# Two-layer conditioned trunk with grouped attention, gated linear attention and feed-forward blocks

A Trainium2 kernel in Tile, and a series of changes to it. Each change is traced through the code, then its result is given.

The kernel keeps the activations of 256 tokens in SBUF as eight [128, 256] slices of `x_all` and streams weights through `wraw`, splitting most into a rounded high part and a remainder so that `mm3` can form a product from three matmuls. Layer 0 loops over eight head pairs: projections, scores into four PSUM banks, a softmax with its maximum subtracted, transposes of the probabilities, and the weighted sum of values; layer 1 uses gated linear attention, and each layer has a feed-forward part. The modulation terms come from `ada_chunk`, which computes the first chunk by matmul and the others by a multiply and reduce on VectorE. PSUM banks belong to three tags, `p` with 2 slots, `s` with 4 and `t` with 2, and a bank is reused once its last reader has finished. Data dependencies are tracked automatically, while `behind` adds ordering edges among instructions of one engine.

## The inputs

The reference program's inputs, by name, type and shape:

~~~text
x: float32 [1, 256, 1024]
c: float32 [1, 1024]
w_in_a: float32 [1, 1024, 9216]
w_out_a: float32 [1, 1024, 1024]
rel_bias: float32 [32, 48]
w_in_b: float32 [1, 1024, 3088]
w_gate_b: float32 [1, 16, 512]
b_gate_b: float32 [1, 512]
gnorm_b: float32 [1, 256]
w_out_b: float32 [1, 1024, 1024]
norm_mix: float32 [2, 1024]
norm_ffn: float32 [2, 1024]
w_ada: float32 [2, 1024, 6144]
b_ada: float32 [2, 6144]
w_up: float32 [2, 1024, 5632]
conv_w: float32 [2, 3, 5632]
conv_b: float32 [2, 5632]
w_down: float32 [2, 2816, 1024]
norm_final: float32 [1024]
~~~

## The kernel

This version passes the check below. Parts that the changes do not touch are left out, as marked.

~~~python
import math
from contextlib import ExitStack, contextmanager
import numpy as np
import concourse.bass as bass
import concourse.tile as tile
from concourse import mybir
from concourse.masks import make_identity
from concourse._compat import with_exitstack
F32 = mybir.dt.float32
EXP_LN = "natural_log_exp_and_others"
F32R = mybir.dt.float32r
U32 = mybir.dt.uint32
AF = mybir.ActivationFunctionType
ALU = mybir.AluOpType
P = 128
D = 1024
T = 256
KT = D // P
E = 64
NPAIR = 8
NG = 3
FF = 2816
NFF = FF // P
NH_B = 4
CH = 64
EPS = 1e-6
NEG = -1e30
CONFIGS = ((128, 1), (512, 4), (2048, 16))
N_BUCKETS = 32
MAX_DISTANCE = 2048
ROWS = ((0, 512), (2, 128), (1, 128))
NROW = 768
KEYS = T + 2 * CH
C_BADA = 0
C_NMIX = C_BADA + 96
C_NFFN = C_NMIX + 16
C_NFIN = C_NFFN + 16
C_BG = C_NFIN + 8
C_GN = C_BG + 4
C_CW = C_GN + 2
C_CB = C_CW + 2 * 3 * 44
C_END = C_CB + 2 * 44
ADA_ORDER = [x for kt in range(KT) for x in ((0, kt), (1, kt))]
# ... lines 44 to 47 left out
def trunk(ctx: ExitStack, tc: tile.TileContext, I, out):
    nc = tc.nc
    PSUM = bass.MemoryType.PSUM
    const = ctx.enter_context(tc.tile_pool(name="const", bufs=1))
    state = ctx.enter_context(tc.tile_pool(name="state", bufs=1))
    wraw = ctx.enter_context(tc.tile_pool(name="wraw", bufs=4))
    wspl = ctx.enter_context(tc.tile_pool(name="wspl", bufs=3))
    tmp = ctx.enter_context(tc.tile_pool(name="tmp", bufs=3))
    psum = ctx.enter_context(tc.tile_pool(name="psum", bufs=2, space=PSUM))
    dram = ctx.enter_context(tc.tile_pool(name="dram", bufs=1, space=bass.MemoryType.DRAM))
    cycle = iter("pstspsts" * 1000)
    def bank(name="ps", tag=None):
        tag = tag or next(cycle)
        return psum.tile([P, 512], F32, tag=tag, name=name, bufs={"p": 2, "s": 4, "t": 2}[tag])
    mm = nc.tensor.matmul
    def exp_ln_after(last):
        with tc.issue_after(last.ins):
            nc.scalar.preload_act_table_set(EXP_LN)
    c_row = wspl.tile([P, 2048], F32, tag="whi", name="c_row")
    nc.scalar.dma_start(c_row[:1, :D], I["c"])
    c_col = const.tile([P, 2 * KT], F32, name="c_col")
    nc.scalar.dma_start(c_col, I["c_col"])
    x_all = state.tile([P, KT, T], F32, name="x_all")
    x = [x_all[:, kt, :] for kt in range(KT)]
    for i in range(2):
        nc.sync.dma_start(x_all[:, 4 * i : 4 * i + 4, :], I["xR"][:, 4 * i : 4 * i + 4, :])
    small = const.tile([P, C_END], F32, name="small")
    nc.scalar.dma_start(small[:, :C_CW], I["small"][:, :C_CW])
    tab = const.tile([33, 48], F32, name="tab")
    nc.scalar.dma_start(tab[:32, :], I["rel_bias"])
    nc.vector.memset(tab[32:33, :], 1.0)
    oh = wspl.tile([P, 2048], F32, tag="whi", name="oh")
    nc.scalar.dma_start(oh[:33, :NROW], I["onehot"])
    def col(at):
        return small[:, at : at + 1]
    ones_d = const.tile([P, P], F32, name="ones_d")
    nc.vector.memset(ones_d, 1.0 / D)
    eps = const.tile([P, 1], F32, name="eps")
    nc.vector.memset(eps, EPS)
    ident = const.tile([P, P], F32, name="ident")
    make_identity(nc, ident)
    one_b = const.tile([P, 32], F32, name="one_b")
    def scale_terms(sub):
        at = C_BADA + 24 * sub + 8
        b = small[:, at : at + 96].rearrange("p (l k) -> p l k", l=2)[:, :, 0:KT]
        g = small[:, (C_NMIX, C_NFFN)[sub] :][:, 0:16].rearrange("p (l k) -> p l k", l=2)
        return nc.vector.scalar_tensor_tensor(one_b[:, 16 * sub : 16 * sub + 16].rearrange("p (l k) -> p l k", l=2), b, 1.0, g,
                                              op0=ALU.add, op1=ALU.mult)
    def keep_warm(n):
        ps = bank("warm")
        for i in range(n):
            mm(ps[:, :P], ones_d, ones_d, start=True, stop=True)
    keep_warm(4)
    c_bc = const.tile([P, D], F32, name="c_bc")
    for n in range(2):
        ps = bank("cb", "t")
        last_c = mm(ps, ones_d[:1, :], c_row[:1, 512 * n : 512 * n + 512], start=True, stop=True)
        silu = nc.scalar.activation(c_bc[:, 512 * n : 512 * n + 512], ps, AF.Silu, scale=float(D))
    silu_c = const.tile([P, 2 * KT], F32, name="silu_c")
    silu = nc.scalar.activation(silu_c, c_col, AF.Silu)
    mod = {}
    def ada_chunk(l, n, dmas=1):
        raw = wraw.tile([P, 2048], F32, tag="raw", name="ada_raw")
        for i in range(dmas):
            c = slice(2048 * i // dmas, 2048 * (i + 1) // dmas)
            nc.sync.dma_start(raw[:, c], I["w_ada"][l, n][:, c])
        if (l, n) == (0, 0):
            ps = bank("mod", "p")
            for i in range(2 * KT):
                mm(ps[:, 2 * (i % 2) : 2 * (i % 2) + 2], raw[:, P * i : P * i + P], silu_c[:, i // 2 * 2 : i // 2 * 2 + 2],
                   start=(i == 0), stop=(i == 2 * KT - 1))
        for s in range(2):
            piece, kt = ADA_ORDER[2 * n + s]
            if (l, n) == (0, 0):
                dot = ps[:, 2 * s : 2 * s + 1]
            else:
                dot = tmp.tile([P, 1], F32, tag="dot", name="dot", bufs=4)
                w = raw[:, D * s : D * s + D]
                nc.vector.tensor_tensor_reduce(
                    w, w, c_bc, op0=ALU.mult, op1=ALU.add, scale=1.0, scalar=0.0, accum_out=dot,
                )
            m = state.tile([P, 1], F32, tag=f"mod{l}{piece}{kt}", name="mod")
            b = col(C_BADA + 48 * l + 8 * piece + kt)
            if piece in (1, 4):
                g = col((C_NMIX if piece == 1 else C_NFFN) + 8 * l + kt)
                b1 = (16 if piece == 4 else 0) + 8 * l + kt
                last = nc.scalar.activation(m, dot, AF.Identity, scale=g, bias=one_b[:, b1 : b1 + 1])
            else:
                last = nc.scalar.activation(m, dot, AF.Identity, bias=b)
            mod[l, piece, kt] = m
        return last
    last_load, copied, last_lo = [None], [None], [None]
    def split(src, n, dmas=1, after=((), ()), late=(), low=()):
        raw = wraw.tile([P, 2048], F32, tag="raw", name="raw")
        for i in range(dmas):
            c = slice(n * i // dmas, n * (i + 1) // dmas)
            last_load[0] = nc.sync.dma_start(raw[:, c], src[:, c])
        hi = wspl.tile([P, 2048], F32R, tag="whi", name="whi")
        lo = wspl.tile([P, 2048], F32R, tag="wlo", name="wlo")
        for i in range(0, n, n // 2):
            c = slice(i, i + n // 2)
            with behind(*after[i > 0]):
                copied[0] = nc.scalar.copy(hi[:, c], raw[:, c])
        for i in range(0, n, n // 2):
            c = slice(i, i + n // 2)
            with behind(*(late if i else low)):
                last_lo[0] = nc.vector.tensor_tensor(lo[:, c], raw[:, c], hi[:, c].bitcast(F32), op=ALU.subtract)
        return hi, lo
    def mm3(ps, a, b, start, stop):
        mm(ps, a[0], b[0], start=start, stop=False)
        mm(ps, a[0], b[1], start=False, stop=False)
        return mm(ps, a[1], b[0], start=False, stop=stop)
    def hpart(name, dt, n=KT):
        return [state.tile([P, T], dt, tag=f"{name}{k}", name=name) for k in range(n)]
    norm_ops = []
    def rstd_of(squares, n=D, tag=None):
        ps = bank("ms", tag)
        for i, sq in enumerate(squares):
            a = mm(ps[:, :T], ones_d, sq, start=(i == 0), stop=(i == len(squares) - 1))
        ln = tmp.tile([P, T], F32, tag="ln", name="ln", bufs=2)
        nc.scalar.activation(ln, ps[:, :T], AF.Ln, bias=eps[:, 0:1], scale=D / n)
        r = tmp.tile([P, T], F32, tag="rstd", name="rstd", bufs=2)
        norm_ops[:] = a, nc.scalar.activation(r, ln, AF.Exp, scale=-0.5)
        return r
    sums = {}
    def add_square(kt):
        sq = tmp.tile([P, T], F32, tag="sq", name="sq")
        i = nc.scalar.activation(sq, x[kt], AF.Square)
        def add(part, other):
            acc = tmp.tile([P, T], F32, tag="sqacc", name="sqacc")
            last_sum[:] = [(nc.gpsimd if kt < 3 else nc.vector).tensor_tensor(acc, sums[part], other, op=ALU.add)]
            sums[part] = acc
        part = 2 if kt < 3 else kt // 7
        if kt in (0, 3, 7):
            sums[part] = sq
        else:
            add(part, sq)
        if kt == 5:
            add(0, sums[2])
            sixth[1:] = last_sum
        if kt < 6:
            squared[0] = i
    def shift(pool, columns):
        pad = pool.tile([P, columns], F32, tag=f"pad{len(pads)}", name="pad")
        pads.append(pad)
# ... lines 193 to 196 left out
    def by_residue(ap):
        return ap.rearrange("p (i r) -> p r i", r=4)
    def in_order(ap):
        return ap.rearrange("p (r i) -> p i r", r=4)
    def grouped(ap):
        return ap.rearrange("p (r i) -> p r i", r=4)
    def as_tokens(ap):
        return ap.rearrange("p (i r) -> p i r", r=4)
# ... lines 205 to 207 left out
    def behind(*those):
        with ExitStack() as st:
            for i in those:
                st.enter_context(tc.issue_after(i.ins))
            yield
    def normed(l, sub, r, kt):
        xr = tmp.tile([P, T], F32, tag="xr", name="xr")
        a, sh = mod[l, 3 * sub + 1, kt], mod[l, 3 * sub, kt]
        nc.vector.scalar_tensor_tensor(xr, x[kt], a[:, 0:1], r, op0=ALU.mult, op1=ALU.mult)
        hi, lo = h_hi[kt][:, :], h_lo[kt][:, :]
        i = nc.scalar.activation(hi, xr, AF.Identity, bias=sh[:, 0:1])
        j = nc.vector.scalar_tensor_tensor(
            lo, xr, sh[:, 0:1], hi.bitcast(F32), op0=ALU.add, op1=ALU.subtract
        )
        chain[kt] = chain[7] = i, j
        return h_hi[kt], h_lo[kt]
    early_x = [state.tile([P, T + 16], F32, tag=f"ex{k}", name="early_x") for k in range(KT)]
    last_x, last_sum = [None, None], []
    def shift_columns(l, sub):
        with behind(*chain[7]):
            for kt in range(KT):
                nc.scalar.copy(early_x[kt][:, T : T + 1], mod[l, 3 * sub, kt])
    sixth = [None]
    def scale(l, sub, kt):
        i = nc.scalar.mul(early_x[kt][:, 0:T], x[kt], mod[l, 3 * sub + 1, kt][:, 0:1])
        if kt == 5:
            sixth[:1] = [i]
    def load_early(src):
        early = wraw.tile([P, 2048], F32, tag="raw", name="raw")
        nc.sync.dma_start(early[:, 0 : KT * P], src[:, 0 : KT * P])
        return early
    def all_normed(l, sub, tag, early):
        ps = bank("early", tag)
        def products(tiles):
            for kt in tiles:
                mm(ps[:, 0 : T + 1], early[:, P * kt : P * kt + P], early_x[kt][:, 0 : T + 1],
                   start=(kt == 0), stop=(kt == KT - 1))
        products(range(2))
        r = rstd_of([sums[0], sums[1]], tag="p")
        with behind(norm_ops[0]):
            products(range(2, KT))
        def whole(out):
            dot = tmp.tile([P, 1], F32, tag="dot", name="dot", bufs=4)
            nc.scalar.copy(dot, ps[:, T : T + 1])
            nc.vector.tensor_tensor(out, ps[:, 0:T], r, op=ALU.mult)
            nc.scalar.activation(out, out, AF.Identity, bias=dot[:, 0:1])
            return out
        return [normed(l, sub, r, kt) for kt in range(KT)], whole
    def residual(l, sub, kt, ps):
        g = mod[l, 3 * sub + 2, kt]
        with behind(*(last_sum if kt == 7 else ())):
            i = last_x[kt // 7] = nc.vector.scalar_tensor_tensor(x[kt], ps, g[:, 0:1], x[kt], op0=ALU.mult, op1=ALU.add)
        if kt < 6:
            squared[1] = i
    def parts(w, at, n=P):
        return w[0][:, at : at + n], w[1][:, at : at + n]
    rows_d = dram.tile([16, NROW], F32, name="rows_d")
    at_pool = tc.tile_pool(name="att", bufs=2)
    att = at_pool.__enter__()
    shift(att, 24)
    rows = att.tile([16, NROW], F32, tag="pt", name="rows")
    def load_bias(u):
        r, both = rows_d[:, :], []
        for hh in range(2):
            b = att.tile([P, KEYS + 2], F32, tag=f"bias{hh}", name="bias")
            at = r.offset + (2 * u + hh) * NROW
            for odd in range(2):
                own = slice(CH * odd, CH * odd + CH)
                nc.sync.dma_start(b[own, 2 * CH :], bass.AP(r.tensor, at + odd, [[4, CH], [1, T + 2]]))
                nc.sync.dma_start(b[own, 0 : 2 * CH].rearrange("p (g x) -> p g x", g=2),
                                  bass.AP(r.tensor, at + 512, [[1, CH], [P, 2], [1, CH]]))
            both.append(b[:, :])
        return both
    sq = wspl.tile([P, 2048], F32, tag="wlo", name="sq").rearrange("p (k t) -> p k t", k=KT)
    with behind(last_c):
        keep_warm(4)
    nc.vector.tensor_tensor(sq[:, 0:4, :], x_all[:, 0:4, :], x_all[:, 0:4, :], op=ALU.mult)
    with behind(silu):
        for i in (4, 6):
            last_sq = nc.scalar.activation(sq[:, i : i + 2, :], x_all[:, i : i + 2, :], AF.Square)
    for m in (2, 1):
        last_add = nc.vector.tensor_tensor(sq[:, 0:m, :], sq[:, 0:m, :], sq[:, m : 2 * m, :], op=ALU.add)
    with behind(last_add):
        scale_terms(0)
    exp_ln_after(last_sq)
    r = rstd_of([sq[:, i, :] for i in (0, 4, 5, 6, 7)])
    rows_ps, at = [], 0
    with behind(norm_ops[0]):
        keep_warm(3)
        for i, (g, n) in enumerate(ROWS):
            c = slice(at, at + n)
            ps = bank("rows", "tts"[i])[:16, 0:n]
            rows_ps.append((ps, c))
            mm(ps, tab[:, 16 * g : 16 * g + 16], oh[:33, c], start=True, stop=True)
            at += n
    first = norm_ops[1:]
    w0, h = [], []
    for kt in range(KT):
        with behind(*first):
            term = ada_chunk(0, kt, dmas=2 if kt < 2 else 1)
        h.append(normed(0, 0, r, kt))
        if kt:
            w0.append(split(I["w0"][kt], 15 * P))
        else:
            with behind(chain[0][1]):
                w0.append(split(I["w0"][kt], 15 * P, 2, after=((term,), (chain[0][0],))))
            with behind(copied[0]):
                for ps, c in rows_ps:
                    nc.scalar.copy(rows[:, c], ps)
            first = (last_lo[0],)
        if kt == 1:
            scale_terms(1)
    with tc.issue_after(last_load[0].ins):
        nc.sync.dma_start(rows_d, rows)
# ... lines 322 to 324 left out
    def next_ada():
        if rest:
            ada_chunk(*rest.pop(0))
    heads = [slice(E * hh, E * hh + E) for hh in range(2)]
    def scores(q, k):
        s = [bank("s", "s") for _ in range(4)]
        for h in range(2):
            n = T + 2 * h
            for i, (a, b) in enumerate(((0, 0), (1, 0), (0, 1))):
                for hh, e in enumerate(heads):
                    last = mm(s[2 * h + hh][:, 0:n], q[0][a][e, P * h : P * h + P], k[0][b][e, 0:n], start=(i == 0), stop=(i == 2))
        own_keys = [(h, g, hh, odd) for h in range(2) for g in (1, 2) for hh, odd in ((0, 0), (1, 1), (0, 1), (1, 0))]
        with behind(last):
            for h, g, hh, odd in own_keys:
                at = T + 2 * h + CH * (g - 1)
                e, to = heads[hh], slice(CH * odd, CH * odd + CH)
                own = slice(P * h + CH * odd, P * h + CH * odd + CH)
                last = mm(s[2 * h + hh][to, at : at + CH], q[g][e, own], k[g][e, own], start=True, stop=True)
        return s, last
    def maxima(s, bias):
        m = tmp.tile([P, 16], F32, tag="m", name="m")
        prob = [att.tile([P, KEYS + 2], F32, tag="prob", name="prob", bufs=6) for _ in range(4)]
        for i in range(4):
            h, b = i // 2, bias[i % 2]
            n = KEYS + 2 * h
            back = bass.AP(b.tensor, b.offset + n - 1, [b.ap[0], [-1, n]])
            nc.vector.tensor_tensor_reduce(
                prob[i][:, 0:n], s[i][:, 0:n], back,
                op0=ALU.add, op1=ALU.max, scale=1.0, scalar=-3e38, accum_out=m[:, i : i + 1],
            )
        return prob, m
    def probabilities(prob, m):
        normed_p = []
        for h in range(2):
            rs, n = slice(2 * h, 2 * h + 2), KEYS + 2 * h
            nc.vector.tensor_scalar(m[:, 4:8][:, rs], m[:, 0:4][:, rs], -1.0, None, op0=ALU.mult)
            for i in (2 * h, 2 * h + 1):
                c = prob[i][:, 0:n]
                nc.scalar.activation(c, c, AF.Exp, bias=m[:, 4 + i : 5 + i], accum_out=m[:, 8 + i : 9 + i])
            nc.vector.reciprocal(m[:, 12:16][:, rs], m[:, 8:12][:, rs])
            for i in (2 * h, 2 * h + 1):
                f = m[:, 12 + i : 13 + i]
                pn = att.tile([P, KEYS], F32, tag="pn", name="pn", bufs=4)
                nc.vector.tensor_scalar(grouped(pn[:, 0:T]), by_residue(prob[i][:, 0:T]), f, None, op0=ALU.mult)
                nc.vector.tensor_scalar(pn[:, T:KEYS], prob[i][:, T + 2 * h : n], f, None, op0=ALU.mult)
                normed_p.append(pn)
        return normed_p, att.tile([P, 4, KEYS], F32, tag="pt", name="pt")
    def turn(tiles, normed_p, pt):
        for i in tiles:
            t = bank("t", "ttss"[i])
            for j in range(3):
                c = slice(P * j, P * j + P)
                last = nc.tensor.transpose(t[:, c], normed_p[i][:, c], ident)
            (nc.vector.tensor_copy if i % 2 else nc.scalar.copy)(pt[:, i, :], t[:, 0:KEYS])
        return last
    def outputs(u, v, pt):
        po = bank("po", "t")
        for n in range(2):
            for hh, e in ((1, heads[1]), (0, heads[0])):
                mm(po[e, :T].rearrange("p (a b) -> p a b", a=2), v[n][:, e], pt[:, hh::2, P * n : P * n + P], start=(n == 0), stop=False)
        for r in range(4):
            for hh, e in enumerate(heads):
                at = P * (r % 2) + P + E * hh
                last = mm(po[e, CH * r : CH * r + CH], v[r // 2][:, at : at + E],
                   pt[:, r // 2 * 2 + hh, T + CH * (r % 2) : T + CH * (r % 2) + CH], start=False, stop=(r == 3))
        hi = att.tile([P, T], F32R, tag=f"ohi{u}", name="ohi", bufs=1)
        lo = att.tile([P, T], F32R, tag=f"olo{u}", name="olo", bufs=1)
        src, hv, lv = in_order(po[:, :T]), as_tokens(hi), as_tokens(lo)
        nc.scalar.copy(hv, src)
        nc.vector.tensor_tensor(lv, src, hv.bitcast(F32), op=ALU.subtract)
        o_hi.append(hi)
        o_lo.append(lo)
        return last
    last_q = [None]
    def evacuate(q, k, g, pq, pk):
        if g:
            last_q[0] = nc.scalar.mul(q[g], pq, 0.125)
            return nc.vector.tensor_copy(k[g], pk)
        qh, ql = q[0]
        nc.scalar.mul(qh, pq, 0.125)
        nc.vector.scalar_tensor_tensor(ql, pq, 0.125, qh.bitcast(F32), op0=ALU.mult, op1=ALU.subtract)
        pk = in_order(pk)
        kh, kl = (as_tokens(z[:, 0:T]) for z in k[0])
        nc.scalar.copy(kh, pk)
        return nc.vector.tensor_tensor(kl, pk, kh.bitcast(F32), op=ALU.subtract)
    def by_group(v, pv, copy):
        top, low = slice(0, CH), slice(CH, P)
        copy(v[top, 0 : 2 * P], pv[top, 0 : 2 * P])
        copy(v[low, :].rearrange("p (g x) -> p g x", g=3)[:, ::2, :], pv[low, 0 : 3 * P].rearrange("p (g x) -> p g x", g=3)[:, ::2, :])
        copy(v[low, P : 2 * P], pv[top, 2 * P : 3 * P])
        copy(v[top, 2 * P : 3 * P], pv[low, P : 2 * P])
    def new_qk():
        q = [[att.tile([P, T], F32R, tag=f"q0{i}", name="q") for i in range(2)]]
        k = [[att.tile([P, T + 2], F32R, tag=f"k0{i}", name="k") for i in range(2)]]
        for z in k[0]:
            nc.gpsimd.memset(z[:, T:].bitcast(F32), 0.0)
        for g in (1, 2):
            q.append(att.tile([P, T], F32, tag=f"q{g}", name="q"))
            k.append(att.tile([P, T], F32, tag=f"k{g}", name="k"))
        return q, k
    def values(u, half, pv):
        with behind(*chain[7]):
            w = split(I["wv"][u - 1, half], 1536)
        for k4 in range(4):
            kt = 4 * half + k4
            wv = parts(w, 384 * k4, 384)
            for t in range(2):
                ht = [y[:, P * t : P * t + P] for y in h[kt]]
                end = mm3(pv[t][:, :384], ht, wv, kt == 0, kt == KT - 1)
        return end
    def queries(u, g, q, k, tag="p", after=()):
        w = split(I["wqk"][u - 2, g], 2048, after=(after, after))
        pqk = bank("pqk", tag)
        pq, pk = pqk[:, :T], pqk[:, T:]
        for kt in range(KT):
            s, e = kt == 0, kt == KT - 1
            mm3(pq, parts(w, 2 * P * kt), h[kt], s, False)
            end = mm3(pk, parts(w, 2 * P * kt + P), h[kt], False, e)
            if kt == 3:
                middle = end
        with behind(evacuate(q, k, g, pq, pk)):
            next_ada()
        return middle, end
    def by_groups(pv, other=nc.scalar.copy):
        v = [att.tile([P, NG * P], F32, tag=f"v{t}", name="v") for t in range(2)]
        for n in range(2):
            by_group(v[n], pv[n], (nc.scalar.copy, other)[n])
        return v
    def bias_of(u):
        with tc.issue_after(last_load[0].ins):
            return load_bias(u)
# ... lines 456 to 460 left out
    for kt in range(KT):
        whi, wlo = w0[kt]
        hhi, hlo = h[kt]
        for part, (w, y) in enumerate(((whi, hhi), (whi, hlo), (wlo, hhi))):
            s, e = part == kt == 0, part == 2 and kt == KT - 1
            for t in range(2):
                mm(pv[t][:, : NG * P], y[:, P * t : P * t + P], w[:, 6 * P : 9 * P], start=s, stop=e)
            for at, ps in ((0, pqk0), (9 * P, pqk1)):
                for i in range(2 * NG):
                    mm(ps[i], w[:, at + P * i : at + P * i + P], y, start=s and i % 2 == 0, stop=e and i % 2 == 1)
    qk0, qk1 = new_qk(), new_qk()
    v = by_groups(pv, nc.vector.tensor_copy)
    for qk, pqk, g in ((qk0, pqk0, 0), (qk1, pqk1, 0), (qk0, pqk0, 1), (qk0, pqk0, 2), (qk1, pqk1, 1), (qk1, pqk1, 2)):
        evacuate(*qk, g, pqk[2 * g], pqk[2 * g + 1])
    pv = [bank("pv", "p") for _ in range(2)]
    end = values(1, 0, pv)
    bias = bias_of(0)
    with behind(end):
        s, last = scores(*qk0)
    with behind(last):
        values(1, 1, pv)
    v0, v = v, by_groups(pv)
    before = probabilities(*maxima(s, bias))
    qk = new_qk()
    with behind(last):
        end = queries(2, 0, *qk, tag="t", after=last_q)
    bias1 = bias_of(1)
    with behind(end[1]):
        s, last = scores(*qk1)
    raised = maxima(s, bias1)
    for u in range(2, NPAIR):
        if u > 2:
            bias = bias_of(u)
            qk = new_qk()
            with behind(last):
                queries(u, 0, *qk)
        with behind(last):
            middle, end = queries(u, 1, *qk)
        if u == 2:
            bias = bias_of(u)
            with tc.issue_after(last_load[0].ins):
                nc.sync.dma_start(x_all, I["xT"])
        with behind(middle):
            turn((0, 1), *before)
        with behind(end):
            turned = turn((2, 3), *before)
        if u == 2:
            turned_pt, before = before[1], probabilities(*raised)
        middle, end = queries(u, 2, *qk)
        if u == 2:
            with behind(end):
                outputs(0, v0, turned_pt)
                turn((0, 1), *before)
        pv = [bank("pv", "p") for _ in range(2)]
        end = values(u, 0, pv)
        if u == 2:
            with behind(end):
                turned = turn((2, 3), *before)
        if u < NPAIR - 1:
            end = values(u, 1, pv)
        with behind(end, turned):
            s, last = scores(*qk)
        with behind(last):
            last = outputs(u - 1, v, before[1])
        if u == NPAIR - 1:
            with behind(last):
                values(u, 1, pv)
        v = by_groups(pv)
        before = probabilities(*maxima(s, bias))
    def between(n, kt):
        if (n, kt) == (0, 3):
            turn((0, 1), *before)
        elif (n, kt) == (0, 6):
            turn((2, 3), *before)
        elif (n, kt) == (1, 3):
            outputs(NPAIR - 1, v, before[1])
    def project(src, o_of, l, sub, between=None):
        ends = []
        shift_columns(l, 1)
        def tile_of(n):
            ps = [bank("py", ("sppt" if between else "ppst")[n])] * 2
            if n == 3:
                ps[1] = bank("py", "s")
            return split(src[n], 2048), ps
        def products(n, w, ps, order):
            for kt, i in order:
                with behind(*(ends[n - 2 :][:1] if (n, kt) == (2, 2) else ())):
                    e = mm3(ps[i][:, T * i : T * i + T], parts(w, 2 * P * kt + P * i), o_of(kt),
                            kt == 0 and (n == 3 or i == 0), kt == KT - 1 and (n == 3 or i == 1))
                if between and i == 1 and n < 2:
                    with behind(e):
                        between(n, kt)
            return e
        def leave(n, ps):
            for i in range(2):
                residual(l, sub, 2 * n + i, ps[i][:, T * i : T * i + T])
                add_square(2 * n + i)
                scale(l, 1, 2 * n + i)
        order = [(kt, i) for kt in range(KT) for i in range(2)]
        first = []
        if between:
            first = [tile_of(n) for n in range(2)]
            for n in range(2):
                products(n, *first[n], order[:-2])
        for n in range(4):
            w, ps = first[n] if n < len(first) else tile_of(n)
            if n == 3:
                order.sort(key=lambda x: x[1])
            ends.append(products(n, w, ps, order[-2:] if n < len(first) else order))
            if n == 3:
                early = load_early(I["w_up"][l, 0])
            leave(n, ps)
            if n < len(first):
                next_ada()
        return early
# ... lines 576 to 578 left out
    def ffn(l, early):
# ... lines 580 to 583 left out
        with tc.tile_pool(name=f"ffn{l}", bufs=2) as pool:
            shift(pool, 16)
            g_hi = [pool.tile([P, T], F32R, tag=f"ghi{i}", name="ghi", bufs=1) for i in range(NFF)]
            g_lo = [pool.tile([P, T], F32R, tag=f"glo{i}", name="glo", bufs=1) for i in range(NFF)]
            shift(pool, 8)
            level = {kt: [pool.tile([P, T], F32R, tag=f"lv{kt}{s}", name="lv", bufs=1) for s in range(2)] for kt in (6, 7)}
            for i in range(NFF):
# ... lines 591 to 595 left out
                if i == 0:
# ... lines 597 to 602 left out
                    with behind(*chain[5]):
                        pu = [whole(pool.tile([P, T], F32, tag="u", name="u")), pab[:, :T]]
                elif i == 1:
                    pu = [pab1[:, :T], pab1[:, T:]]
                else:
                    with behind(*(chain[5], chain[7])[min(i - 2, 1)]):
                        w = split(I["w_up"][l, i], 2048)
                    pab = bank("pab")
                    pu = [pab[:, :T], pab[:, T:]]
                    for kt in range(KT):
                        hk = level.get(kt, h[kt]) if i in (2, 12) else h[kt]
                        for s in range(2):
                            mm3(pu[s], parts(w, 2 * P * kt + P * s), hk, kt == 0 and s == 0, kt == KT - 1 and s == 1)
                ab = []
                for s in range(2):
                    f = i + NFF * s
                    cw = [col(C_CW + 132 * l + 44 * j + f) for j in range(3)]
                    r = pool.tile([P, T], F32, tag=f"r{s}", name="r")
                    u = pu[s]
                    nc.scalar.activation(r, u[:, :T], AF.Identity, scale=cw[2], bias=col(C_CB + 44 * l + f))
                    nc.vector.scalar_tensor_tensor(r[:, 1:T], u[:, 0 : T - 1], cw[1], r[:, 1:T],
                                                   op0=ALU.mult, op1=ALU.add)
                    nc.vector.scalar_tensor_tensor(r[:, 2:T], u[:, 0 : T - 2], cw[0], r[:, 2:T],
                                                   op0=ALU.mult, op1=ALU.add)
                    ab.append(r)
                sa = pool.tile([P, T], F32, tag="sa", name="sa")
                silu = nc.scalar.activation(sa, ab[0], AF.Silu)
                g32 = pool.tile([P, T], F32, tag="g32", name="g32")
                nc.vector.tensor_tensor(g32, sa, ab[1], op=ALU.mult)
                nc.scalar.copy(g_hi[i], g32)
                last_g = nc.vector.tensor_tensor(g_lo[i], g32, g_hi[i].bitcast(F32), op=ALU.subtract)
                if l == 0 and i % 5 == 4 and i < 20:
                    with behind(*chain[7]):
                        next_ada()
            exp_ln_after(silu)
            if l == 0:
                shift_columns(1, 0)
            for f2 in range(0, KT, 2):
# ... lines 641 to 643 left out
                for half, f in ((0, 0), (0, 1), (1, 0), (1, 1)):
                    w = split(I["w_down"][l, f2 + f, half], 11 * P)
                    for j in range(11):
                        i = 11 * half + j
                        last_pd[0] = mm3(pd[f][:, :T], parts(w, P * j), (g_hi[i], g_lo[i]), i == 0, i == NFF - 1)
                early = load_early(I["w_qk_b"][0]) if (l, f2) == (0, 6) else None
                for f in range(2):
                    residual(l, 1, f2 + f, pd[f][:, :T])
                    add_square(f2 + f)
                    if l == 0:
                        scale(1, 0, f2 + f)
                    if l == 1 and f2 + f < KT - 1:
                        nc.scalar.mul(x[f2 + f], x[f2 + f], col(C_NFIN + f2 + f))
# ... lines 657 to 661 left out
    gl_pool = tc.tile_pool(name="gla", bufs=1)
    gla = gl_pool.__enter__()
    def gt(shape, name, dt=F32, bufs=1, tag=None):
        return gla.tile(shape, dt, tag=tag or name, name=name, bufs=bufs)
# ... lines 666 to 668 left out
    nbg = gt([P, NH_B], "nbg")
    nc.vector.tensor_scalar(nbg, small[:, C_BG : C_BG + 4], -1.0, None, op0=ALU.mult)
    PARTS = ((0, 1), (1, NH_B - 1))
    keep = gt([P, (NH_B - 1) * T], "keep", tag="D1")
# ... lines 673 to 683 left out
    def log_gates():
        with behind(*chain[5]):
            w_gl = split(I["w_glr"], 7 * 16 + P)
        ps = bank("glr", "t")
        for kt in range(KT):
            mm3(ps[:, :T], parts(w_gl, 16 * kt), h[kt], kt == 0, kt == KT - 1)
        glr = gt([16, T], "glr")
        glr_copy.append(nc.vector.tensor_copy(glr, ps[:16, :T]))
        shift(gla, 8)
        return [gates_of(*part, glr) for part in PARTS]
    def gates_of(first, n, glr):
        def new(name, tag, columns=n * T):
            return gt([P, columns], name, tag=f"{tag}{min(first, 1)}")
        nz = new("nz", "A")
        for i in range(n):
            hd = first + i
            ps = bank("z", "sstt"[hd])
            mm(ps[:, :T], w_g[:, P * hd : P * hd + P], glr, start=True, stop=True)
            nc.scalar.activation(nz[:, T * i : T * i + T], ps[:, :T], AF.Identity,
                                 scale=-1.0, bias=nbg[:, hd : hd + 1])
        ea = new("ea", "B")
        nc.scalar.activation(ea, nz, AF.Abs)
        nc.scalar.activation(ea, ea, AF.Exp, scale=-1.0)
        nc.scalar.activation(ea, ea, AF.Ln, bias=1.0)
        sp = new("sp", "C")
        nc.vector.scalar_tensor_tensor(sp, nz, 0.0, ea, op0=ALU.max, op1=ALU.add)
        cs = new("cs", "cs")
        nc.vector.tensor_tensor_scan(cs, keep[:, : n * T], sp, 0.0, op0=ALU.mult, op1=ALU.add)
        cs3 = cs.rearrange("p (n c) -> p n c", c=CH)
        last = cs3[:, :, CH - 1 : CH]
# ... lines 714 to 716 left out
        e_d, e_q, e_k = (new(name, t) for name, t in (("e_d", "D"), ("e_q", "A"), ("e_k", "B")))
        nc.scalar.activation(e_d, dl, AF.Exp, scale=1.0 / 16)
        nc.scalar.activation(e_q, cs, AF.Exp, scale=-1.0 / 16)
        nc.scalar.activation(e_k, cs, AF.Exp, scale=1.0 / 16)
        dec = new("dec", "dec", 4 * n)
        nc.scalar.activation(dec, last.rearrange("p n c -> p (n c)"), AF.Exp, scale=-1.0 / 16)
        return e_q, e_k, e_d, dec
    pv = [[bank("pv", tg) for _ in range(2)] for tg in "ps"]
    for n in range(4):
        with behind(*((), chain[5], chain[7], glr_copy)[n]):
            w = split(I["w_v_b"][n], 2048) if n else w_first
            if n > 1:
                next_ada()
# ... lines 730 to 746 left out
    def states(hd):
        if hd == 0:
# ... lines 749 to 751 left out
            for kt in range(KT):
                mm3(pk, parts(w, P * kt), h[kt], kt == 0, kt == KT - 1)
        else:
            w = split(I["w_qk_b"][hd], 2048)
            pqk = bank("pqk", "p")
# ... lines 757 to 763 left out
        c = slice(T * own, T * own + T)
        q_t, k_t, k_d = (gt([P, T], nm, bufs=2) for nm in ("q_t", "k_t", "k_d"))
        nc.vector.tensor_tensor(k_d, pk, e_d[:, c], op=ALU.mult)
        nc.vector.scalar_tensor_tensor(q_t, pq, P ** -0.5, e_q[:, c], op0=ALU.mult, op1=ALU.mult)
        last_key = nc.vector.tensor_tensor(k_t, pk, e_k[:, c], op=ALU.mult)
        ps = bank("kdt", "t")
        kd = gt([P, T], "kdT", bufs=2)
        for t in range(2):
            c = slice(P * t, P * t + P)
# ... lines 773 to 775 left out
        for t in range(2):
            c = slice(P * t, P * t + P)
            mm(pa[:, c], k_t[:, c], q_t[:, c], start=True, stop=True)
        a_t = gt([P, 2, P], "a_t", bufs=2)
        nc.gpsimd.memset(a_t, 0.0)
# ... lines 781 to 799 left out
    def output(hd, *state):
        normed_output(hd, products(hd, *state))
# ... lines 802 to 814 left out
    def normed_output(hd, po, after=()):
        sq = gt([P, 2 * T], "osq", bufs=1)
        nc.scalar.activation(sq, po, AF.Square)
        acc = gt([P, T], "oacc", bufs=1)
        nc.vector.tensor_tensor(acc, sq[:, 0:T], sq[:, T : 2 * T], op=ALU.add)
        with behind(*after):
            rr = rstd_of([acc], 256, "s")
        on = gt([P, 2, T], f"on{hd}")
        for et in range(2):
            nc.vector.scalar_tensor_tensor(on[:, et, :], po[:, T * et : T * et + T], col(C_GN + et), rr,
                                           op0=ALU.mult, op1=ALU.mult)
        o_n.append(on)
    r_g = []
    def level_tiles():
        tiles = []
        for tag in ("A0", "B0", "C0", "cs0"):
            tiles.append(gt([P, T], "lv", F32R, tag=tag))
            with behind(turned_keys[0]):
                nc.scalar.copy(tiles[-1], h[len(tiles) // 3][1 - len(tiles) % 2])
        return tiles[0:2], tiles[2:4]
# ... lines 835 to 888 left out
    def turned(tiles):
        for kt in tiles:
            for t, own in enumerate(halves):
                i = nc.tensor.transpose(y_ps[t][kt // 4][:, P * (kt % 4) : P * (kt % 4) + P], x[kt][:, own], ident)
        return i
    def mean_square(parts):
        for part in parts:
            for t, own in enumerate(halves):
                i = mm(ps[:, 2 * t : 2 * t + 2], sums[part][:, own], ones_d[:, 0:2], start=(part == t == 0), stop=(part == t == 1))
        return i
# ... lines 899 to 906 left out
    ln = tmp.tile([P, 4], F32, tag="m", name="ln")
    nc.scalar.activation(ln, ps[:, 0:4], AF.Ln, bias=eps[:, 0:1])
    r = tmp.tile([P, 4], F32, tag="m", name="rstd")
    nc.scalar.activation(r, ln, AF.Exp, scale=-0.5)
    y = wspl.tile([P, 2048], F32, tag="whi", name="y")
# ... lines 912 to 937 left out
def _laid_out(a):
    A = {}
    def vec(v):
        return v.reshape(-1, P).T
# ... lines 942 to 967 left out
    def pairs(w):
        n = w.shape[1] // 256
        return w.reshape(KT, P, n, 256).transpose(2, 1, 0, 3).reshape(n, P, 2048)
# ... lines 971 to 989 left out
def build(arrays):
    import concourse.bacc as bacc
    nc = bacc.Bacc("TRN2", target_bir_lowering=False, num_devices=1, dynamic_dma_scratch_size=4096)
    I = {
        k: nc.dram_tensor(f"in_{k}", v.shape, mybir.dt.from_np(v.dtype), kind="ExternalInput").ap()
        for k, v in arrays.items()
    }
    out = nc.dram_tensor("out_y", (T, D), F32, kind="ExternalOutput").ap()
    with tile.TileContext(nc, schedule_with_timeline_sim=True) as tc:
        trunk(tc, I, out)
    return nc
def kernel(**inputs):
    from concourse.bass_utils import run_bass_kernel_spmd
    arrays = _laid_out({k: np.asarray(v) for k, v in inputs.items()})
    nc = build(arrays)
    r = run_bass_kernel_spmd(nc, [{f"in_{k}": v for k, v in arrays.items()}], core_ids=[0])
    y = r.results[0]["out_y"]
    return np.ascontiguousarray(y.reshape(1, T, D))
~~~

## The check

Each version is built for the chip and then run in the instruction-level simulator with its race detector on. The run must end, and the outputs must be finite and agree with the reference within bounds. A version can fail by a data race (a PSUM bank conflict among them), a semaphore race, a deadlock, NaN or inf, wrong values, a read of memory that it has not written, or a refusal by the build. The simulator fills memory that was never written with NaN and refuses most reads of bytes that still belong to an earlier tile. Tile gives a tile its slot at its first write; tiles of one tag take their slots in the order in which the code first writes them, while other ready work may be reordered; a deadlock over slots is found when the kernel is built.

## Change 1, to the kernel above

~~~diff
--- before.py
+++ after.py
@@ -112,7 +112,7 @@
             c = slice(2048 * i // dmas, 2048 * (i + 1) // dmas)
             nc.sync.dma_start(raw[:, c], I["w_ada"][l, n][:, c])
         if (l, n) == (0, 0):
-            ps = bank("mod", "p")
+            ps = bank("mod", "t")
             for i in range(2 * KT):
                 mm(ps[:, 2 * (i % 2) : 2 * (i % 2) + 2], raw[:, P * i : P * i + P], silu_c[:, i // 2 * 2 : i // 2 * 2 + 2],
                    start=(i == 0), stop=(i == 2 * KT - 1))
~~~

The change allocates the `mod` accumulation bank of `ada_chunk(0, 0)` under PSUM tag `t` instead of tag `p`. Two things are to be checked: whether the two `cb` banks are released without waiting on `mod`, and whether a `t` slot held by the `rows` banks can be freed before `mod` is first written, given the `behind` chain from `term` through `copied[0]` to the `rows` copies.

Both `cb` banks use tag `t`, which has 2 slots. Each is written by a matmul of `ones_d[:1, :]` with `c_row` and read by the activation into `c_bc`. `cycle` gives its first two letters to `keep_warm` and its third, `t`, to the `ms` bank of `rstd_of`, which the `AF.Ln` activation reads. None of these operands comes from `mod`, so all three banks are released without it.

The string `"tts"[i]` puts the first two `rows` banks on `t`. They are written before `mod` in the code and fill 2 of 2 slots. Their reader is `nc.scalar.copy(rows[:, c], ps)` under `behind(copied[0])`, and `copied[0]` is the second half copy of the split with `after=((term,), (chain[0][0],))`, so it stands behind `chain[0][0]`.

`chain[0][0]` reads `sh`, made from `ps[:, 0:1]` of `mod`; `term` reads the other slice. Thus `mod` waits for a `rows` slot, the `rows` copies wait for `copied[0]`, that waits for `chain[0][0]`, and that waits for the matmuls into `mod`. The circle closes and the build deadlocks.

Verdict: it deadlocks.

Result: the version deadlocked.

~~~text
DeadlockException: Deadlock detected!
Tile k_916 (needed by I-918, InstMemset from kernel.py::420) is waiting for a slot of tag 'k00' of pool 'att' (bufs=2); all of that tag's slots are held by k_722, k_732.
Tile k_917 (needed by I-919, InstMemset from kernel.py::420) is waiting for a slot of tag 'k01' of pool 'att' (bufs=2); all of that tag's slots are held by k_723, k_733.
Tile ada_raw_242 (needed by I-243, InstDMACopy from kernel.py::113) is waiting for a slot of tag 'raw' of pool 'wraw' (bufs=4); all of that tag's slots are held by ada_raw_178, ada_raw_218, raw_206, raw_233.
Tile mod_181 (needed by I-182, InstMatmult from kernel.py::117) is waiting for a slot of tag 't' of pool 'psum' (bufs=2); all of that tag's slots are held by rows_172, rows_174.
[cut]
~~~

## Change 2, to the kernel above

~~~diff
--- before.py
+++ after.py
@@ -112,7 +112,7 @@
             c = slice(2048 * i // dmas, 2048 * (i + 1) // dmas)
             nc.sync.dma_start(raw[:, c], I["w_ada"][l, n][:, c])
         if (l, n) == (0, 0):
-            ps = bank("mod", "p")
+            ps = bank("mod", "t")
             for i in range(2 * KT):
                 mm(ps[:, 2 * (i % 2) : 2 * (i % 2) + 2], raw[:, P * i : P * i + P], silu_c[:, i // 2 * 2 : i // 2 * 2 + 2],
                    start=(i == 0), stop=(i == 2 * KT - 1))
@@ -285,12 +285,14 @@
     with behind(silu):
         for i in (4, 6):
             last_sq = nc.scalar.activation(sq[:, i : i + 2, :], x_all[:, i : i + 2, :], AF.Square)
-    for m in (2, 1):
-        last_add = nc.vector.tensor_tensor(sq[:, 0:m, :], sq[:, 0:m, :], sq[:, m : 2 * m, :], op=ALU.add)
-    with behind(last_add):
-        scale_terms(0)
+    for n in (0, 4):
+        for m in (2, 1):
+            last_add = nc.vector.tensor_tensor(sq[:, n : n + m, :], sq[:, n : n + m, :], sq[:, n + m : n + 2 * m, :], op=ALU.add)
+        if n == 0:
+            with behind(last_add):
+                last_add = scale_terms(0)
     exp_ln_after(last_sq)
-    r = rstd_of([sq[:, i, :] for i in (0, 4, 5, 6, 7)])
+    r = rstd_of([sq[:, 0, :], sq[:, 4, :]])
     rows_ps, at = [], 0
     with behind(norm_ops[0]):
         keep_warm(3)
@@ -300,7 +302,7 @@
             rows_ps.append((ps, c))
             mm(ps, tab[:, 16 * g : 16 * g + 16], oh[:33, c], start=True, stop=True)
             at += n
-    first = norm_ops[1:]
+    first = norm_ops[1], last_add
     w0, h = [], []
     for kt in range(KT):
         with behind(*first):
@@ -341,8 +343,9 @@
                 own = slice(P * h + CH * odd, P * h + CH * odd + CH)
                 last = mm(s[2 * h + hh][to, at : at + CH], q[g][e, own], k[g][e, own], start=True, stop=True)
         return s, last
-    def maxima(s, bias):
+    def probabilities(s, bias):
         m = tmp.tile([P, 16], F32, tag="m", name="m")
+        normed_p = []
         prob = [att.tile([P, KEYS + 2], F32, tag="prob", name="prob", bufs=6) for _ in range(4)]
         for i in range(4):
             h, b = i // 2, bias[i % 2]
@@ -352,9 +355,6 @@
                 prob[i][:, 0:n], s[i][:, 0:n], back,
                 op0=ALU.add, op1=ALU.max, scale=1.0, scalar=-3e38, accum_out=m[:, i : i + 1],
             )
-        return prob, m
-    def probabilities(prob, m):
-        normed_p = []
         for h in range(2):
             rs, n = slice(2 * h, 2 * h + 2), KEYS + 2 * h
             nc.vector.tensor_scalar(m[:, 4:8][:, rs], m[:, 0:4][:, rs], -1.0, None, op0=ALU.mult)
@@ -480,14 +480,14 @@
     with behind(last):
         values(1, 1, pv)
     v0, v = v, by_groups(pv)
-    before = probabilities(*maxima(s, bias))
+    before = probabilities(s, bias)
     qk = new_qk()
     with behind(last):
         end = queries(2, 0, *qk, tag="t", after=last_q)
-    bias1 = bias_of(1)
+    bias = bias_of(1)
     with behind(end[1]):
         s, last = scores(*qk1)
-    raised = maxima(s, bias1)
+    next_before = probabilities(s, bias)
     for u in range(2, NPAIR):
         if u > 2:
             bias = bias_of(u)
@@ -504,12 +504,11 @@
             turn((0, 1), *before)
         with behind(end):
             turned = turn((2, 3), *before)
-        if u == 2:
-            turned_pt, before = before[1], probabilities(*raised)
         middle, end = queries(u, 2, *qk)
         if u == 2:
             with behind(end):
-                outputs(0, v0, turned_pt)
+                outputs(0, v0, before[1])
+                before = next_before
                 turn((0, 1), *before)
         pv = [bank("pv", "p") for _ in range(2)]
         end = values(u, 0, pv)
@@ -526,7 +525,7 @@
             with behind(last):
                 values(u, 1, pv)
         v = by_groups(pv)
-        before = probabilities(*maxima(s, bias))
+        before = probabilities(s, bias)
     def between(n, kt):
         if (n, kt) == (0, 3):
             turn((0, 1), *before)
~~~

The change moves bank `mod` to tag `t`, sums the squares into two slices, and merges `maxima` into `probabilities`, called for pair 1 before the loop. Two things are to be checked: whether pair 1's `pn` tiles can wait for slots without holding up pair 0's `turn` calls, and whether `mod` can take a `t` slot from the `rows` banks without their copies waiting on `term`.

Pair 0's four `pn` tiles fill the 4 slots of that tag, so pair 1's wait for pair 0's transposes. In `probabilities` all four `tensor_tensor_reduce` calls come before the first `pn`. They need 4 `prob` tiles: 6 slots less pair 0's 4 leave 2, and two more come free as pair 0's `prob` tiles are scaled into its `pn`. The four `s` banks of `scores(*qk1)` are therefore read, and `turn((2, 3), *before)` can have them while pair 1's `pn` waits. This place holds.

Tag `t` has 2 slots. `"tts"[i]` gives both to the first two `rows` banks, written before `mod` in the code. They are freed by `nc.scalar.copy(rows[:, c], ps)` under `behind(copied[0])`. `copied[0]` is the second half copy of `split(I["w0"][kt], 15 * P, 2, ...)`, behind `chain[0][0]`; the first half is behind `term`.

Both `term` and `chain[0][0]` use values computed from `mod`. So `mod` needs a `rows` slot, that slot needs the `rows` copies, these need `copied[0]`, and it needs `mod`. The new square sums leave this circle closed: deadlock at the build.

Verdict: it deadlocks.

Result: the version deadlocked.

~~~text
DeadlockException: Deadlock detected!
Tile k_915 (needed by I-917, InstMemset from kernel.py::420) is waiting for a slot of tag 'k00' of pool 'att' (bufs=2); all of that tag's slots are held by k_721, k_731.
Tile k_916 (needed by I-918, InstMemset from kernel.py::420) is waiting for a slot of tag 'k01' of pool 'att' (bufs=2); all of that tag's slots are held by k_722, k_732.
Tile ada_raw_241 (needed by I-242, InstDMACopy from kernel.py::113) is waiting for a slot of tag 'raw' of pool 'wraw' (bufs=4); all of that tag's slots are held by ada_raw_177, ada_raw_217, raw_205, raw_232.
Tile mod_180 (needed by I-181, InstMatmult from kernel.py::117) is waiting for a slot of tag 't' of pool 'psum' (bufs=2); all of that tag's slots are held by rows_171, rows_173.
[cut]
~~~

## Change 3, to the kernel above

~~~diff
--- before.py
+++ after.py
@@ -112,7 +112,7 @@
             c = slice(2048 * i // dmas, 2048 * (i + 1) // dmas)
             nc.sync.dma_start(raw[:, c], I["w_ada"][l, n][:, c])
         if (l, n) == (0, 0):
-            ps = bank("mod", "p")
+            ps = bank("mod", "t")
             for i in range(2 * KT):
                 mm(ps[:, 2 * (i % 2) : 2 * (i % 2) + 2], raw[:, P * i : P * i + P], silu_c[:, i // 2 * 2 : i // 2 * 2 + 2],
                    start=(i == 0), stop=(i == 2 * KT - 1))
@@ -341,8 +341,9 @@
                 own = slice(P * h + CH * odd, P * h + CH * odd + CH)
                 last = mm(s[2 * h + hh][to, at : at + CH], q[g][e, own], k[g][e, own], start=True, stop=True)
         return s, last
-    def maxima(s, bias):
+    def probabilities(s, bias):
         m = tmp.tile([P, 16], F32, tag="m", name="m")
+        normed_p = []
         prob = [att.tile([P, KEYS + 2], F32, tag="prob", name="prob", bufs=6) for _ in range(4)]
         for i in range(4):
             h, b = i // 2, bias[i % 2]
@@ -352,9 +353,6 @@
                 prob[i][:, 0:n], s[i][:, 0:n], back,
                 op0=ALU.add, op1=ALU.max, scale=1.0, scalar=-3e38, accum_out=m[:, i : i + 1],
             )
-        return prob, m
-    def probabilities(prob, m):
-        normed_p = []
         for h in range(2):
             rs, n = slice(2 * h, 2 * h + 2), KEYS + 2 * h
             nc.vector.tensor_scalar(m[:, 4:8][:, rs], m[:, 0:4][:, rs], -1.0, None, op0=ALU.mult)
@@ -480,14 +478,13 @@
     with behind(last):
         values(1, 1, pv)
     v0, v = v, by_groups(pv)
-    before = probabilities(*maxima(s, bias))
+    before = probabilities(s, bias)
     qk = new_qk()
     with behind(last):
         end = queries(2, 0, *qk, tag="t", after=last_q)
     bias1 = bias_of(1)
     with behind(end[1]):
         s, last = scores(*qk1)
-    raised = maxima(s, bias1)
     for u in range(2, NPAIR):
         if u > 2:
             bias = bias_of(u)
@@ -505,7 +502,7 @@
         with behind(end):
             turned = turn((2, 3), *before)
         if u == 2:
-            turned_pt, before = before[1], probabilities(*raised)
+            turned_pt, before = before[1], probabilities(s, bias1)
         middle, end = queries(u, 2, *qk)
         if u == 2:
             with behind(end):
@@ -526,7 +523,7 @@
             with behind(last):
                 values(u, 1, pv)
         v = by_groups(pv)
-        before = probabilities(*maxima(s, bias))
+        before = probabilities(s, bias)
     def between(n, kt):
         if (n, kt) == (0, 3):
             turn((0, 1), *before)
~~~

The change moves bank `mod` to tag `t` and merges `maxima` into `probabilities`, so pair 1's score banks are read only after pair 0's `turn` calls in the code. Two things are to be checked: whether `mod` gets a `t` slot without the `rows` copies waiting on `term`, and whether pair 1's `s` banks can be released without depending on the `turn((2, 3), *before)` transposes that need them.

The bank `mod` now asks for one of 2 `t` slots. The first two `rows` banks, `"tts"[i]` for `i` 0 and 1, are written earlier in the code and occupy both. Each is released by `nc.scalar.copy(rows[:, c], ps)`, traced under `behind(copied[0])`. `copied[0]` is the later of two copies in the split with `after=((term,), (chain[0][0],))`, so it follows `chain[0][0]`, the activation with `bias=sh[:, 0:1]`. That `sh` is `mod[0, 0, 0]`, computed from `ps[:, 0:1]` of the bank `mod`, while `term` reads `ps[:, 2:3]`. Hence `mod` waits on the `rows` copies, they on `copied[0]`, it on `chain[0][0]`, and that on `mod`: a closed circle.

Pair 1's four `s` banks are read by the four `tensor_tensor_reduce` calls at the head of `probabilities(s, bias1)`. Their inputs are `s` and `bias1`, and their `prob` outputs need 4 of 6 slots, two free and two released once pair 0's `pn` are written. Though later in the code, they are ready work that may run ahead of `turn((2, 3), *before)` and free its banks. The `mod` circle alone stops the build, with a deadlock.

Verdict: it deadlocks.

Result: the version deadlocked.

~~~text
DeadlockException: Deadlock detected!
Tile k_916 (needed by I-918, InstMemset from kernel.py::418) is waiting for a slot of tag 'k00' of pool 'att' (bufs=2); all of that tag's slots are held by k_722, k_732.
Tile k_917 (needed by I-919, InstMemset from kernel.py::418) is waiting for a slot of tag 'k01' of pool 'att' (bufs=2); all of that tag's slots are held by k_723, k_733.
Tile ada_raw_242 (needed by I-243, InstDMACopy from kernel.py::113) is waiting for a slot of tag 'raw' of pool 'wraw' (bufs=4); all of that tag's slots are held by ada_raw_178, ada_raw_218, raw_206, raw_233.
Tile mod_181 (needed by I-182, InstMatmult from kernel.py::117) is waiting for a slot of tag 't' of pool 'psum' (bufs=2); all of that tag's slots are held by rows_172, rows_174.
[cut]
~~~

## Change 4, to the kernel above

~~~diff
--- before.py
+++ after.py
@@ -341,8 +341,9 @@
                 own = slice(P * h + CH * odd, P * h + CH * odd + CH)
                 last = mm(s[2 * h + hh][to, at : at + CH], q[g][e, own], k[g][e, own], start=True, stop=True)
         return s, last
-    def maxima(s, bias):
+    def probabilities(s, bias):
         m = tmp.tile([P, 16], F32, tag="m", name="m")
+        normed_p = []
         prob = [att.tile([P, KEYS + 2], F32, tag="prob", name="prob", bufs=6) for _ in range(4)]
         for i in range(4):
             h, b = i // 2, bias[i % 2]
@@ -352,9 +353,6 @@
                 prob[i][:, 0:n], s[i][:, 0:n], back,
                 op0=ALU.add, op1=ALU.max, scale=1.0, scalar=-3e38, accum_out=m[:, i : i + 1],
             )
-        return prob, m
-    def probabilities(prob, m):
-        normed_p = []
         for h in range(2):
             rs, n = slice(2 * h, 2 * h + 2), KEYS + 2 * h
             nc.vector.tensor_scalar(m[:, 4:8][:, rs], m[:, 0:4][:, rs], -1.0, None, op0=ALU.mult)
@@ -480,14 +478,14 @@
     with behind(last):
         values(1, 1, pv)
     v0, v = v, by_groups(pv)
-    before = probabilities(*maxima(s, bias))
+    before = probabilities(s, bias)
     qk = new_qk()
     with behind(last):
         end = queries(2, 0, *qk, tag="t", after=last_q)
-    bias1 = bias_of(1)
+    bias = bias_of(1)
     with behind(end[1]):
         s, last = scores(*qk1)
-    raised = maxima(s, bias1)
+    next_before = probabilities(s, bias)
     for u in range(2, NPAIR):
         if u > 2:
             bias = bias_of(u)
@@ -504,12 +502,11 @@
             turn((0, 1), *before)
         with behind(end):
             turned = turn((2, 3), *before)
-        if u == 2:
-            turned_pt, before = before[1], probabilities(*raised)
         middle, end = queries(u, 2, *qk)
         if u == 2:
             with behind(end):
-                outputs(0, v0, turned_pt)
+                outputs(0, v0, before[1])
+                before = next_before
                 turn((0, 1), *before)
         pv = [bank("pv", "p") for _ in range(2)]
         end = values(u, 0, pv)
@@ -526,7 +523,7 @@
             with behind(last):
                 values(u, 1, pv)
         v = by_groups(pv)
-        before = probabilities(*maxima(s, bias))
+        before = probabilities(s, bias)
     def between(n, kt):
         if (n, kt) == (0, 3):
             turn((0, 1), *before)
~~~

The change merges `maxima` into `probabilities` and computes pair 1's probabilities before the loop, keeping them in `next_before` until pair 0's `outputs` is written. Two things are to be checked: whether pair 1's four `pn` tiles can wait for their slots without blocking anything that pair 0's `turn` calls need, and whether `before` and `bias` name the right pair at every `turn`, `outputs` and `probabilities` call.

Pair 0 fills the 4 `pn` slots; pair 1's `pn` tiles wait for pair 0's transposes. `turn((0, 1), *before)` takes two `t` banks, freed by earlier evacuations, and follows `middle` of `queries(u, 1, *qk)`, which reads weights and `h`. `turn((2, 3), *before)` takes two `s` banks, held by `scores(*qk1)` until pair 1's four reductions read them. These precede every pair 1 `pn`, and their 4 `prob` tiles fit: 2 of 6 slots are free and pair 0's scaling releases more. Tag `pt` has 2 slots, for `rows` and pair 0; pair 1's `pt` is first written in its own `turn`, which the code places after pair 0's `outputs`. The waiting `pn` writes block none of this, since other ready VectorE work may pass them.

`bias` is pair 0's for the first call, then `bias_of(1)` for `next_before`, then `bias_of(u)` inside the loop ahead of that pair's call. At `u == 2`, `before` is pair 0 for both `turn` calls and for `outputs(0, v0, before[1])`. It then becomes `next_before`, so the next two `turn` calls and `outputs(u - 1, v, before[1])` use pair 1 with pair 1's `v`. Every call names its own pair.

Verdict: it passes the check.

Result: the version passed the check.

## Change 5, to the kernel above

~~~diff
--- before.py
+++ after.py
@@ -103,29 +103,19 @@
         ps = bank("cb", "t")
         last_c = mm(ps, ones_d[:1, :], c_row[:1, 512 * n : 512 * n + 512], start=True, stop=True)
         silu = nc.scalar.activation(c_bc[:, 512 * n : 512 * n + 512], ps, AF.Silu, scale=float(D))
-    silu_c = const.tile([P, 2 * KT], F32, name="silu_c")
-    silu = nc.scalar.activation(silu_c, c_col, AF.Silu)
     mod = {}
     def ada_chunk(l, n, dmas=1):
         raw = wraw.tile([P, 2048], F32, tag="raw", name="ada_raw")
         for i in range(dmas):
             c = slice(2048 * i // dmas, 2048 * (i + 1) // dmas)
             nc.sync.dma_start(raw[:, c], I["w_ada"][l, n][:, c])
-        if (l, n) == (0, 0):
-            ps = bank("mod", "p")
-            for i in range(2 * KT):
-                mm(ps[:, 2 * (i % 2) : 2 * (i % 2) + 2], raw[:, P * i : P * i + P], silu_c[:, i // 2 * 2 : i // 2 * 2 + 2],
-                   start=(i == 0), stop=(i == 2 * KT - 1))
         for s in range(2):
             piece, kt = ADA_ORDER[2 * n + s]
-            if (l, n) == (0, 0):
-                dot = ps[:, 2 * s : 2 * s + 1]
-            else:
-                dot = tmp.tile([P, 1], F32, tag="dot", name="dot", bufs=4)
-                w = raw[:, D * s : D * s + D]
-                nc.vector.tensor_tensor_reduce(
-                    w, w, c_bc, op0=ALU.mult, op1=ALU.add, scale=1.0, scalar=0.0, accum_out=dot,
-                )
+            dot = tmp.tile([P, 1], F32, tag="dot", name="dot", bufs=4)
+            w = raw[:, D * s : D * s + D]
+            nc.vector.tensor_tensor_reduce(
+                w, w, c_bc, op0=ALU.mult, op1=ALU.add, scale=1.0, scalar=0.0, accum_out=dot,
+            )
             m = state.tile([P, 1], F32, tag=f"mod{l}{piece}{kt}", name="mod")
             b = col(C_BADA + 48 * l + 8 * piece + kt)
             if piece in (1, 4):
~~~

The change removes `silu_c` and the matmul path of `ada_chunk(0, 0)`, so that chunk also uses `tensor_tensor_reduce` against `c_bc`. Two things are to be checked: whether `behind(silu)` still orders the squares correctly with `silu` naming the last `c_bc` activation, and whether `I["w_ada"][0, 0]` is laid out with each output's weights along the free axis of its partition, as `w` times `c_bc` requires.

With `silu_c` gone, `silu` names the activation that writes the second half of `c_bc`. `behind(silu)` places the two `AF.Square` activations after it on ScalarE. They read only `x_all`, so the edge changes their position and not their values. This place holds.

In the version it starts from, `raw[:, P * i : P * i + P]` is the stationary operand and `silu_c` the moving one. The Trainium skill's page "TensorE: Matmul & The Clock Gate" gives the product as `lhsT.T @ rhs`, so the element at partition p, column `P * i + m` multiplies the input feature on p and contributes to output m. Even `i` belongs to `s` 0 and odd `i` to `s` 1. That path is right, so it fixes the layout of `I["w_ada"][0, 0]`, which the diff leaves as it was.

The new code multiplies `raw[:, D * s : D * s + D]` by `c_bc` and sums along the free axis, which credits that element to output p. Each `dot` also mixes four even and four odd blocks. `mod[0, 0, 0]` and `mod[0, 1, 0]` are wrong, `normed(0, 0, r, 0)` applies them to 128 channels, and the output has wrong values.

Verdict: it gives wrong values.

Result: the version gave wrong values.

~~~text
output 0 (1, 256, 1024): relative error 1.152e+00 (under 2e-2 is asked for); farthest at (0, 48, 946): 18.76418113708496 for -16.2291259765625
~~~
